# A change to a kernel

A Trainium2 kernel in Tile. Each change is traced through the code before it is run; then its result is given, and at the end why.

## The inputs

From the reference program:

~~~python
D_MODEL = 1024
BATCH = 1
SEQ = 1024
DEPTH = 2
DEC_BATCH = 1
DEC_SEQ = 64
PAST_LEN = 512
CHUNK = 64
N_MIXERS = 2
N_ATTN_LAYERS = (DEPTH + 1) // 2
N_SSM_LAYERS = DEPTH // 2
N_HEADS = 16
N_KV_HEADS = 4
HEAD_DIM = D_MODEL // N_HEADS
Q_PER_KV = N_HEADS // N_KV_HEADS
QKV_DIM = (N_HEADS + 2 * N_KV_HEADS) * HEAD_DIM
ROT_DIM = HEAD_DIM // 4
ROPE_THETA = 500000.0
WINDOW = 128
BAND_CHUNKS = WINDOW // CHUNK
GROUP_SIZE = 16
N_GROUPS = D_MODEL // GROUP_SIZE
STATE_DIM = 64
D_FF = 2816
CONV_WIDTH = 3
NORM_EPS = 1e-6
NEG_INF = -1e30
kernel_name = 'swa_sink_s5_convffn_stream_step'
_drawn_inputs = setup_inputs
def setup_inputs(seed: int = 0) -> dict:
    key = jax.random.key(seed)
    ks = iter(jax.random.split(key, 40))
    f32 = jnp.float32
    def nrm(shape, scale=1.0):
        return jax.random.normal(next(ks), shape, f32) * scale
    na, ns = N_ATTN_LAYERS, N_SSM_LAYERS
    win_rows = min(WINDOW, PAST_LEN)
    lam_im = jnp.pi * jnp.arange(STATE_DIM, dtype=f32)[None, None, :] + nrm((ns, N_GROUPS, STATE_DIM), 0.01)
    return {
        'x_prompt': nrm((BATCH, SEQ, D_MODEL)),
        'x_sample': nrm((DEC_BATCH, DEC_SEQ, D_MODEL)),
        'cache_k': nrm((na, DEC_BATCH, win_rows, N_KV_HEADS, HEAD_DIM)),
        'cache_v': nrm((na, DEC_BATCH, win_rows, N_KV_HEADS, HEAD_DIM)),
        'state_ssm_re': nrm((ns, DEC_BATCH, N_GROUPS, STATE_DIM), 0.5),
        'state_ssm_im': nrm((ns, DEC_BATCH, N_GROUPS, STATE_DIM), 0.5),
        'cache_conv': nrm((DEPTH, DEC_BATCH, CONV_WIDTH - 1, 2 * D_FF)),
        'g_pre_mix': 1.0 + nrm((DEPTH, D_MODEL), 0.05),
        'g_post_mix': 1.0 + nrm((DEPTH, D_MODEL), 0.05),
        'g_pre_ffn': 1.0 + nrm((DEPTH, D_MODEL), 0.05),
        'g_post_ffn': 1.0 + nrm((DEPTH, D_MODEL), 0.05),
        'w_qkv': nrm((na, D_MODEL, QKV_DIM), D_MODEL ** -0.5),
        'b_qkv': nrm((na, QKV_DIM), 0.02),
        'attn_sinks': nrm((na, N_HEADS), 0.5),
        'w_o': nrm((na, D_MODEL, D_MODEL), D_MODEL ** -0.5),
        'b_o': nrm((na, D_MODEL), 0.02),
        'ssm_lam_re': -0.5 + nrm((ns, N_GROUPS, STATE_DIM), 0.01),
        'ssm_lam_im': lam_im,
        'ssm_log_dt': jax.random.uniform(next(ks), (ns, N_GROUPS), f32, math.log(1e-3), math.log(1e-1)),
        'ssm_b_re': nrm((ns, N_GROUPS, STATE_DIM, GROUP_SIZE), (2 * GROUP_SIZE) ** -0.5),
        'ssm_b_im': nrm((ns, N_GROUPS, STATE_DIM, GROUP_SIZE), (2 * GROUP_SIZE) ** -0.5),
        'ssm_c_re': nrm((ns, N_GROUPS, GROUP_SIZE, STATE_DIM), (2 * STATE_DIM) ** -0.5),
        'ssm_c_im': nrm((ns, N_GROUPS, GROUP_SIZE, STATE_DIM), (2 * STATE_DIM) ** -0.5),
        'ssm_d': nrm((ns, D_MODEL)),
        'w_glu': nrm((ns, D_MODEL, 2 * D_MODEL), D_MODEL ** -0.5),
        'b_glu': nrm((ns, 2 * D_MODEL), 0.02),
        'w_up': nrm((DEPTH, D_MODEL, 2 * D_FF), D_MODEL ** -0.5),
        'conv_w': nrm((DEPTH, CONV_WIDTH, 2 * D_FF), CONV_WIDTH ** -0.5),
        'conv_b': nrm((DEPTH, 2 * D_FF), 0.02),
        'w_down': nrm((DEPTH, D_FF, D_MODEL), D_FF ** -0.5),
    }
def setup_inputs(seed=0):
    import zlib
    import numpy as np
    out = dict(_drawn_inputs(seed))
    spreads = {}
    factors = {'attn_sinks': 8.0, 'ssm_lam_re': 15.91, 'b_glu': 3.101}
    for name, (base, spread) in spreads.items():
        noise = np.random.default_rng([zlib.crc32(name.encode()), seed]).standard_normal(out[name].shape)
        drawn = base * np.exp(spread * noise) if base else spread * noise
        out[name] = jnp.asarray(drawn.astype(out[name].dtype))
    for name, factor in factors.items():
        out[name] = (out[name] * factor).astype(out[name].dtype)
    return out
~~~

## The kernel

This version passes the check below. Parts that the changes do not touch are left out, as marked.

~~~python
import os
import math
from contextlib import ExitStack
import concourse.bass as bass
import concourse.tile as tile
from concourse import mybir
from concourse._compat import with_exitstack
F32 = mybir.dt.float32
F32R = mybir.dt.float32r
I32 = mybir.dt.int32
AF = mybir.ActivationFunctionType
ALU = mybir.AluOpType
AX = mybir.AxisListType
P = 128
D = 1024
KD = 8
SEQ, DEC, PAST = 1024, 64, 512
T = SEQ + DEC
BLK = [(0, 384), (384, 384), (768, 320)]
DFF = 2816
KF = DFF // P
MAGIC = 0x5F3759DF
AHEAD = 2
NC_ = 137
OBC, OCC, OTB = 128, 320, 576
PRM = 852
class Core:
    def __init__(self, ctx, tc, a):
        self.ctx, self.tc, self.nc, self.a = ctx, tc, tc.nc, a
        nc = self.nc
        pool = lambda n, **k: ctx.enter_context(tc.tile_pool(name=n, bufs=1, **k))
# ... lines 32 to 42 left out
        self.wts = pool("wts")
        self.blk = pool("blk")
        self.yp = pool("yp")
        self.tmp = pool("tmp")
        self.small = pool("small")
        self.ps = pool("ps", space=bass.MemoryType.PSUM)
        self.dram = pool("dr", space=bass.MemoryType.DRAM)
        jp = self.col_minus_row()
        self.ident = self.const.tile([P, P], F32, name="ident")
        nc.vector.tensor_scalar(self.ident, jp, 0.0, None, op0=ALU.is_equal)
        self.ones = self.const.tile([P, 1], F32, name="ones")
        nc.vector.memset(self.ones, 1.0 / D)
        pp = a["pp"]
        self.pp = self.const.tile([P, pp.shape[1]], F32, name="ppt")
        nc.gpsimd.dma_start(self.pp, pp)
        self.nsnk = self.const.tile([P, 8], F32, name="nsnk")
        nc.vector.tensor_scalar(self.nsnk, self.pp[:, PPO["snk"]:PPO["snk"] + 8], -1.0, None, op0=ALU.mult)
    def col_minus_row(self):
        jp = self.t4([P, P], "jp", I32)
        self.nc.gpsimd.iota(jp, pattern=[[1, P]], base=0, channel_multiplier=-1)
        return jp
    def bt(self, pool, b, name, dt=F32):
        n = BLK[b][1]
        if b < 2:
            return pool.tile([P, KD, n], dt, name=name, tag=pool.name + "A", bufs=4 if pool is self.blk else 2)
        return pool.tile([P, KD, n], dt, name=name, tag=pool.name + "B", bufs=2 if pool is self.blk else 1)
    def t4(self, shape, name, dt=F32):
        return self.tmp.tile(shape, dt, name=name, tag="t4", bufs=4)
    def big(self, shape, name, dt=F32R):
        return self.wts.tile(shape, dt, name=name, tag="big", bufs=6)
    def pt(self, shape, name):
        return self.prep.tile(shape, F32, name=name, tag="pt", bufs=4)
    def mm_ps(self, name="mm"):
        return self.ps.tile([P, 512], F32, name=name, tag="mm", bufs=6)
    def sm_ps(self, name="sm"):
        return self.ps.tile([P, 512], F32, name=name, tag="sm", bufs=2)
    @staticmethod
    def staged(units, lag=1):
        live = []
        for u in units + [None] * 8:
            if u is not None:
                live.append(u)
            for v in list(reversed(live)):
                if next(v, StopIteration) is StopIteration:
                    live.remove(v)
    @staticmethod
    def tail_order(n, k):
        return [(m, b) for m in range(n - k) for b in range(3)] + [(m, b) for b in range(3) for m in range(n - k, n)]
    def unit(self, src):
        while len(self.wsrc) and len(self.ready) < 1 + AHEAD:
            x = self.wsrc.pop(0)
            self.ready.append((x, self.load_unit(x)))
        x, w = self.ready.pop(0)
        assert x is src or x == src, "order of use"
        return w
    def load_unit(self, src):
        nc = self.nc
        raw = self.wts.tile([P, D], F32, name="raw", bufs=2)
        ap = self.a[src[0]]
        for i in src[1:]:
            ap = ap[i]
        nc.sync.dma_start(raw, ap)
        w = self.big([P, 2, D], "whl")
        nc.scalar.activation(w[:, 0], raw, AF.Copy)
        nc.vector.tensor_sub(w[:, 1], raw, w[:, 0].bitcast(F32))
        return w
    def mm3(self, out, w, sl, xh, xl, start, stop):
        nc = self.nc
        nc.tensor.matmul(out, w[:, 0, sl], xl, start=start, stop=False)
        nc.tensor.matmul(out, w[:, 0, sl], xh, start=False, stop=False)
        nc.tensor.matmul(out, w[:, 1, sl], xh, start=False, stop=stop)
    def rstd(self, src, n):
        nc = self.nc
        sq = []
        for q in range(4):
            sq.append(self.t4([P, 2, n], "sq"))
            nc.scalar.activation(sq[q], src[:, 2 * q:2 * q + 2], AF.Square)
            if q % 2:
                (nc.gpsimd if q == 1 else nc.vector).tensor_add(sq[q - 1], sq[q - 1], sq[q])
        acc = sq[0]
        nc.vector.tensor_add(acc, acc, sq[2])
        nt = (n + P - 1) // P
        st = self.sm_ps("st")
        for i in range(nt):
            w = min(P, n - i * P)
            for h in range(2):
                nc.tensor.matmul(st[:w, i:i + 1], acc[:, h, i * P:i * P + w], self.ones, start=h == 0, stop=h == 1)
        v = self.small.tile([P, 4, 3], F32, name="nv", bufs=3)
        if n % P:
            nc.vector.memset(v, 1.0)
        hx, r, t = v[:, 1, :nt], v[:, 2, :nt], v[:, 3, :nt]
        for s, e, w in ((0, n // P, P), (n // P, nt, n % P)):
            if e > s:
                nc.vector.tensor_scalar(v[:w, 0, s:e], st[:w, s:e], 1e-6, None, op0=ALU.add)
        x = v[:, 0, :nt]
        nc.vector.tensor_scalar(hx, x, -0.5, None, op0=ALU.mult)
        ri = r.bitcast(I32)
        nc.vector.tensor_scalar(ri, x.bitcast(I32), 1, None, op0=ALU.logical_shift_right)
        nc.vector.tensor_scalar(ri, ri, -1.0, float(MAGIC), op0=ALU.mult, op1=ALU.add)
        for _ in range(3):
            nc.vector.tensor_mul(t, r, r)
            nc.vector.tensor_mul(t, t, hx)
            nc.vector.scalar_tensor_tensor(r, t, 1.5, r, op0=ALU.add, op1=ALU.mult)
        pr = self.sm_ps("pr")
        for i in range(nt):
            w = min(P, n - i * P)
            nc.tensor.transpose(pr[:, i * P:i * P + w], r[:w, i:i + 1].to_broadcast([w, P]), self.ident[:w, :w])
        return pr
    def pre_norm(self, xt, b, g, split=True):
        nc = self.nc
        n = BLK[b][1]
        pr = self.rstd(xt, n)
        if not split:
            h = self.bt(self.blk, b, "h")
            for k in range(KD):
                nc.vector.scalar_tensor_tensor(h[:, k], xt[:, k], g[:, k:k + 1], pr[:, :n], op0=ALU.mult, op1=ALU.mult)
            return h
        hh, hl = self.bt(self.blk, b, "hh", F32R), self.bt(self.blk, b, "hl", F32R)
        for q in range(4):
            t = self.t4([P, 2, n], "nt")
            for k in range(2):
                nc.vector.scalar_tensor_tensor(t[:, k], xt[:, 2 * q + k], g[:, 2 * q + k:2 * q + k + 1], pr[:, :n],
                                               op0=ALU.mult, op1=ALU.mult)
            nc.scalar.activation(hh[:, 2 * q:2 * q + 2], t, AF.Copy)
            nc.vector.tensor_sub(hl[:, 2 * q:2 * q + 2], t, hh[:, 2 * q:2 * q + 2].bitcast(F32))
        return hh, hl
    def post_norm(self, y, b, g, xsrc):
        nc = self.nc
        n = BLK[b][1]
        pr = self.rstd(y, n)
        for q in range(4):
            xl = self.t4([P, 2, n], "xl")
            nc.gpsimd.dma_start(xl, xsrc[:, 2 * q:2 * q + 2])
            for k in range(2 * q, 2 * q + 2):
                nc.vector.scalar_tensor_tensor(y[:, k], y[:, k], g[:, k:k + 1], pr[:, :n], op0=ALU.mult, op1=ALU.mult)
            (nc.gpsimd if q < 2 else nc.vector).tensor_add(y[:, 2 * q:2 * q + 2], y[:, 2 * q:2 * q + 2], xl)
    def ffn(self, i, h, after, side=None):
        nc, tc, a = self.nc, self.tc, self.a
        off = PPO
        cw = lambda j, m: self.pp[:, off["cw"] + (i * 3 + j) * 44 + m:off["cw"] + (i * 3 + j) * 44 + m + 1]
        cb = lambda m: self.pp[:, off["cb"] + i * 44 + m:off["cb"] + i * 44 + m + 1]
        y = [None] * 3
        cst = self.small.tile([P, 44, 2, 2], F32, name="cst", bufs=1)
        def up_tile(m):
            w = self.unit(("w_up", i, m))
            u = self.t4([P, T + 4], "u")
            nc.vector.memset(u[:, 0:2], 0.0)
            c0 = off["cc"] + (i * 44 + m) * 2
            nc.vector.tensor_copy(u[:, SEQ + 2:SEQ + 4], self.pp[:, c0:c0 + 2])
            for b, (t0, n) in enumerate(BLK):
                ps = self.mm_ps()
                for k in range(KD):
                    self.mm3(ps[:, :n], w, slice(k * P, (k + 1) * P), h[b][0][:, k], h[b][1][:, k], k == 0, k == KD - 1)
                np_ = min(n, SEQ - t0)
                nc.scalar.activation(u[:, t0 + 2:t0 + 2 + np_], ps[:, :np_], AF.Copy)
                if np_ < n:
                    nc.scalar.activation(u[:, SEQ + 4:], ps[:, np_:n], AF.Copy)
            nc.vector.tensor_copy(cst[:, m], bass.AP(tensor=u.tensor, offset=u[:, SEQ:SEQ + 2].offset,
                                                     ap=[u.ap[0], [T + 2 - SEQ, 2], [1, 2]]))
            t = self.t4([P, T + 2], "t")
            nc.vector.tensor_scalar(t, u[:, 0:T + 2], cw(0, m), cb(m), op0=ALU.mult, op1=ALU.add)
            nc.vector.scalar_tensor_tensor(t, u[:, 1:T + 3], cw(1, m), t, op0=ALU.mult, op1=ALU.add)
            nc.vector.scalar_tensor_tensor(t, u[:, 2:T + 4], cw(2, m), t, op0=ALU.mult, op1=ALU.add)
            return t
        def g_tile(f):
            ta = up_tile(f)
            nc.scalar.activation(ta, ta, AF.Gelu_apprx_tanh)
            tb = up_tile(KF + f)
            nc.vector.tensor_mul(ta[:, :SEQ], ta[:, :SEQ], tb[:, :SEQ])
            nc.vector.tensor_mul(ta[:, SEQ + 2:], ta[:, SEQ + 2:], tb[:, SEQ + 2:])
            gp = self.big([P, 2, T], "g")
            for s, d, n in ((0, 0, SEQ), (SEQ + 2, SEQ, DEC)):
                nc.scalar.activation(gp[:, 0, d:d + n], ta[:, s:s + n], AF.Copy)
                nc.vector.tensor_sub(gp[:, 1, d:d + n], ta[:, s:s + n], gp[:, 0, d:d + n].bitcast(F32))
            return gp
        def down(c, gs, last):
            ws = [self.unit(("w_down", i, 2 * c + k)) for k in range(2)]
            def part(b):
                t0, n = BLK[b]
                if c == 0:
                    y[b] = self.bt(self.yp, b, "y")
                for m in range(KD):
                    ps = self.mm_ps()
                    for k in range(2):
                        self.mm3(ps[:, :n], ws[k], slice(m * P, (m + 1) * P), gs[k][:, 0, t0:t0 + n], gs[k][:, 1, t0:t0 + n],
                                 k == 0, k == 1)
                    if c == 0:
                        nc.scalar.activation(y[b][:, m], ps[:, :n], AF.Copy)
                    else:
                        nc.vector.tensor_add(y[b][:, m], y[b][:, m], ps[:, :n])
                if last:
                    after(b, y[b])
            for b in range(3):
                part(b)
        prev = None
        for c in range(KF // 2):
            gs = []
            for k in range(2):
                gs.append(g_tile(2 * c + k))
                for _ in range(2):
                    if side is not None:
                        next(side, None)
            if prev is not None:
                down(c - 1, prev, False)
            prev = gs
        nc.gpsimd.dma_start(a["o_conv"][i], cst.rearrange("p m s j -> p (m s j)"))
        down(KF // 2 - 1, prev, True)
    def attention(self, h, after):
        nc, tc, a = self.nc, self.tc, self.a
        off = PPO
        with tc.tile_pool(name="at", bufs=1) as ap:
            kT = ap.tile([P, 2, T + P], F32, name="kT")
            vt = ap.tile([P, 10, 2 * P], F32, name="vt")
            cs = [self.t4([P, T], f"cs{i}") for i in range(2)]
            bv = ap.tile([P, 2 * P], F32, name="bv")
            for i in range(2):
                nc.gpsimd.dma_start(cs[i], a["rope"][:, i])
            nc.gpsimd.dma_start(bv, a["b_v"].to_broadcast([P, 2 * P]))
            nc.gpsimd.dma_start(kT[:, :, T:], a["cache_k"])
            nc.gpsimd.dma_start(vt[:, 9], a["cache_v"])
            swap = [i + 8 if i < 8 else i - 8 if i < 16 else i for i in range(32)]
            q = [None] * 3
            def rope_tile(m, dst):
                w = self.unit(("w_qk", m))
                for b, (t0, n) in enumerate(BLK):
                    ps = self.mm_ps()
                    for k in range(KD):
                        self.mm3(ps[:, :n], w, slice(k * P, (k + 1) * P), h[b][0][:, k], h[b][1][:, k], k == 0, k == KD - 1)
                    x = self.t4([P, 2, n], "rx")
                    bc = off["bqkv"] + m
                    nc.scalar.activation(x[:, 0], ps[:, :n], AF.Identity, bias=self.pp[:, bc:bc + 1])
                    nc.vector.stream_shuffle(x[:, 1], x[:, 0], swap)
                    nc.gpsimd.tensor_mul(x[:, 1], x[:, 1], cs[1][:, t0:t0 + n])
                    nc.vector.tensor_mul(x[:, 0], x[:, 0], cs[0][:, t0:t0 + n])
                    nc.vector.tensor_add(dst(b), x[:, 0], x[:, 1])
            for p in range(2):
                rope_tile(8 + p, lambda b: kT[:, p, BLK[b][0]:BLK[b][0] + BLK[b][1]])
            wv = [self.unit(("w_v", i)) for i in range(2)]
            for tt in range(9):
                b = min(tt // 3, 2)
                o = tt * P - BLK[b][0] if tt < 8 else BLK[2][1] - P
                ps = self.mm_ps()
                for k in range(KD):
                    w, s = wv[k // 4], slice((k % 4) * 256, (k % 4) * 256 + 256)
                    hh, hl = h[b][0][:, k, o:o + P], h[b][1][:, k, o:o + P]
                    nc.tensor.matmul(ps[:, :256], hl, w[:, 0, s], start=k == 0, stop=False)
                    nc.tensor.matmul(ps[:, :256], hh, w[:, 0, s], start=False, stop=False)
                    nc.tensor.matmul(ps[:, :256], hh, w[:, 1, s], start=False, stop=k == KD - 1)
                nc.vector.tensor_add(vt[:, tt], bv, ps[:, :256])
            for p in range(2):
                nc.gpsimd.dma_start(a["o_kp"][:, p], kT[:, p, SEQ - P:SEQ])
                nc.gpsimd.dma_start(a["o_ks"][:, p, :64], kT[:, p, T + 64:])
                nc.gpsimd.dma_start(a["o_ks"][:, p, 64:], kT[:, p, SEQ:T])
            nc.gpsimd.dma_start(a["o_vp"], vt[:, 7])
            nc.gpsimd.dma_start(a["o_vs"][:64], vt[64:, 9])
            nc.gpsimd.dma_start(a["o_vs"][64:], vt[64:, 8])
            for b in range(3):
                q[b] = self.bt(self.yp, b, "q")
# ... lines 301 to 303 left out
            def scores(c, p):
# ... lines 305 to 331 left out
                s4 = self.small.tile([P, 5, 4], F32, name="s4", bufs=3)
# ... lines 333 to 369 left out
                if oh[b] is None:
                    oh[b] = self.bt(self.blk, b, "oh", F32R), self.bt(self.blk, b, "ol", F32R)
                oo = [x[:, p * 4:p * 4 + 4, t0:t0 + 64] for x in oh[b]]
                pr = po[:, :256].rearrange("d (j q) -> d j q", j=4)
                nc.scalar.activation(oo[0], pr, AF.Copy)
                nc.vector.tensor_sub(oo[1], pr, oo[0].bitcast(F32))
            self.staged([scores(c, p) for c in range(17) for p in range(2)])
        y = [None] * 3
        ws = {}
        for m, b in self.tail_order(KD, 5):
            t0, n = BLK[b]
            if True:
                if m not in ws:
                    ws[m] = self.unit(("w_o", m))
                w = ws[m]
                if m == 0:
                    y[b] = self.bt(self.yp, b, "y")
                ps = self.mm_ps()
                for k in range(KD):
                    self.mm3(ps[:, :n], w, slice(k * P, (k + 1) * P), oh[b][0][:, k], oh[b][1][:, k], k == 0, k == KD - 1)
                nc.scalar.activation(y[b][:, m], ps[:, :n], AF.Identity, bias=self.pp[:, off["bo"] + m:off["bo"] + m + 1])
                if m == KD - 1:
                    after(b, y[b])
    def ssm_setup(self):
        nc, a = self.nc, self.a
        NG = 64
        self.prm = self.dram.tile([P, NG, PRM], F32, name="prm")
        self.kd = self.dram.tile([NG * 32, 15, 16], F32, name="kd")
        self.sd = self.dram.tile([P, NG, 2, 16], F32, name="sd")
        self.cf = self.const.tile([P, 5, NG], F32, name="cf")
        self.sg = self.const.tile([P, 2], F32, name="sg")
        nc.vector.memset(self.sg[:64, 0:1], -1.0)
        nc.vector.memset(self.sg[64:, 0:1], 1.0)
        nc.vector.memset(self.sg[:64, 1:2], 1.0)
        nc.vector.memset(self.sg[64:, 1:2], -1.0)
    def ssm_small(self):
        nc, a = self.nc, self.a
        V = nc.vector
        NG = 64
        ta, tb = self.pt([P, 17, NG], "sa"), self.pt([P, 17, NG], "sb")
        pw = [self.pt([P, NG, 16], f"pw{i}") for i in range(2)]
        nc.gpsimd.dma_start(ta[:, 0:3], a["s_lam"])
        lr, li = ta[:, 0], ta[:, 1]
        T1, T2, T3, T4_ = (tb[:, 13 + i] for i in range(4))
        ts = lambda o, i, s1, o1, s2=None, o2=None: V.tensor_scalar(o, i, s1, s2, op0=o1, **({"op1": o2} if o2 is not None else {}))
        MUL, ADD, SUB = ALU.mult, ALU.add, ALU.subtract
        def exp(out, x):
            big = 12582912.0 + 127.0
            ts(T1, x, 1.4426950408889634, MUL, big, ADD)
            ts(T2, T1, big, SUB)
            V.scalar_tensor_tensor(T3, T2, -0.693145751953125, x, op0=MUL, op1=ADD)
            V.scalar_tensor_tensor(T3, T2, -1.42860677e-6, T3, op0=MUL, op1=ADD)
            V.tensor_scalar(T1.bitcast(I32), T1.bitcast(I32), 23, None, op0=ALU.logical_shift_left)
            ts(T2, T3, 1.0 / 40320, MUL)
            for k in range(7, 0, -1):
                V.scalar_tensor_tensor(T2, T2, 1.0 / math.factorial(k), T3, op0=ADD, op1=MUL)
            V.scalar_tensor_tensor(out, T2, 1.0, T1, op0=ADD, op1=MUL)
        dt, mag, ang, sn, cs = (ta[:, 3 + i] for i in range(5))
# ... lines 428 to 450 left out
        pr, pi = pw
# ... lines 452 to 495 left out
    def ssm_chunk(self, q):
        nc, a = self.nc, self.a
        G = nc.vector
# ... lines 499 to 505 left out
        bc = self.prep.tile([P, 4, 160], F32, name="bc")
        pw = self.prep.tile([P, 4, 2, 16], F32, name="pw")
        nc.gpsimd.dma_start(pw, self.sd[:, gs])
        nc.gpsimd.dma_start(bc[:, :, 0:80], a["s_bc"][:, gs])
        bs, bw, ca, cb = (bc[:, :, 16 * i:16 * i + 16] for i in range(4))
        bb, b2, nb, na = bc[:, :, 80:112], bc[:, :, 112:128], bc[:, :, 128:144], bc[:, :, 144:160]
        t1 = self.pt([P, 2, 4, P], "t1")
        tmp = t1[:, 0]
# ... lines 514 to 526 left out
        pp = self.pt([P, 4, 2, P], "pp")
# ... lines 528 to 538 left out
        kt = self.prep.tile([P, P + 16], F32, name="kt")
# ... lines 540 to 579 left out
    def ssm_toeplitz(self, q):
        nc = self.nc
        tl, tp = self.pt([P, 8, P], "tl"), self.pt([P, 8, P], "tp")
        kd = self.kd
        for s in range(8):
            src = bass.AP(tensor=kd.tensor, offset=kd[8 * q * 32:8 * q * 32 + 1, 7 - s].offset, ap=[[240, 16], [7680, 8], [1, P]])
            dst = tl.rearrange("(j s) g f -> j s g f", s=8)[:, s]
            nc.gpsimd.dma_start(dst, src)
        nc.scalar.activation(tp.rearrange("p g (i t) -> p g i t", i=16), tl.rearrange("p g (t i) -> p g i t", i=16), AF.Copy)
        nc.gpsimd.dma_start(self.prm[:, 8 * q:8 * q + 8, 0:P], tp)
    def ssm_prep(self):
        self.prep_ctx = self.tc.tile_pool(name="prep", bufs=1)
        self.prep = self.prep_ctx.__enter__()
        self.ssm_small()
        yield
        for q in range(16):
            self.ssm_chunk(q)
            yield
            if q % 2 == 1:
                self.ssm_toeplitz(q // 2)
                yield
    def ssm_norm(self, xt, b, g):
        nc = self.nc
        t0, n = BLK[b]
        if b == 0:
            self.hd = self.dram.tile([D, 8, NC_], F32, name="hd")
        c0 = t0 // 8
        segs = [(0, n, 0)] if b < 2 else [(0, 256, 0), (256, 320, 33)]
        nb = 48 if b < 2 else 41
        pr = self.rstd(xt, n)
        for q in range(4):
            t = self.t4([P, 2, 8, nb], "nt")
            for k in range(2):
                kk = 2 * q + k
                for u, v, c in segs:
                    nc.vector.scalar_tensor_tensor(t[:, k, :, c:c + (v - u) // 8].rearrange("p s c -> p c s"),
                                                   xt[:, kk, u:v].rearrange("p (c s) -> p c s", s=8), g[:, kk:kk + 1],
                                                   pr[:, u:v].rearrange("p (c s) -> p c s", s=8), op0=ALU.mult, op1=ALU.mult)
                if b == 2:
                    nc.gpsimd.memset(t[:, k, :, 32:33], 0.0)
                nc.gpsimd.dma_start(self.hd[kk * P:kk * P + P, :, c0:c0 + nb], t[:, k])
    def ssm(self, after):
        nc, tc, a = self.nc, self.tc, self.a
        off = PPO
        self.prep_ctx.__exit__(None, None, None)
        U = []
        yd = self.dram.tile([D, 8, NC_], F32, name="yd")
        zh, zl = [None] * 3, [None] * 3
        with tc.tile_pool(name="ss", bufs=1) as sp:
            for i, ng in enumerate((22, 22, 18, 2)):
                if i < 3:
                    u = self.yp.tile([P, ng, NC_], F32, name="U", tag="ypA" if i < 2 else "ypB", bufs=2 if i < 2 else 1)
                else:
                    u = sp.tile([P, ng, NC_], F32, name="U3")
                o = sum((22, 22, 18, 2)[:i])
                nc.gpsimd.dma_start(u, self.hd[o * 16:(o + ng) * 16].rearrange("(g j) s c -> (j s) g c", j=16))
                U += [u[:, g] for g in range(ng)]
            h0 = sp.tile([P, 64], F32, name="h0")
            nc.gpsimd.dma_start(h0, a["s_h0"])
            fin = sp.tile([P, 2, 64, 2], F32, name="fin")
            ys = [None]
            def batch(q):
                pm = self.big([P, 2, PRM], "pm", F32)
                nc.sync.dma_start(pm, self.prm[:, 2 * q:2 * q + 2])
                cos, sin = pm[:, :, OTB:OTB + 138], pm[:, :, OTB + 138:OTB + 276]
                p1, p2 = ([self.mm_ps("p1"), self.mm_ps("p2")])
                v2 = lambda x: x[:, 0:2 * NC_].rearrange("p (g c) -> p g c", g=2)
                for e in range(2):
                    nc.tensor.matmul(v2(p1)[:, e], pm[:, e, OBC:OBC + P], U[2 * q + e], start=True, stop=True)
                    nc.tensor.matmul(v2(p2)[:, e], pm[:, e, OBC + 64:OBC + 192], U[2 * q + e], start=True, stop=True)
                wk = sp.tile([P, 2, 274], F32, name="wk", bufs=3)
# ... lines 651 to 655 left out
                gt = sp.tile([P, 3, 2, 138], F32, name="gt", bufs=3)
# ... lines 657 to 698 left out
            ps = self.sm_ps("fps")
            nc.tensor.matmul(ps[:, :P], perm, fin[:, 1].rearrange("p g s -> p (g s)"), start=True, stop=True)
            fo = sp.tile([P, P], F32, name="fo")
            nc.vector.tensor_add(fo, fin[:, 0].rearrange("p g s -> p (g s)"), ps[:, :P])
            nc.gpsimd.dma_start(a["o_st"], fo)
        y = [None] * 3
        ws = {}
        for m, b in self.tail_order(KD, 2):
            t0, n = BLK[b]
            if True:
                if m not in ws:
                    ws[m] = self.unit(("w_glu", m)), self.unit(("w_glu", m + KD))
                wa, wb = ws[m]
                if m == 0:
                    y[b] = self.bt(self.yp, b, "y")
                pa, pb = self.mm_ps("pa"), self.mm_ps("pb")
                for ps, w in ((pb, wb), (pa, wa)):
                    for k in range(KD):
                        self.mm3(ps[:, :n], w, slice(k * P, (k + 1) * P), zh[b][:, k], zl[b][:, k], k == 0, k == KD - 1)
                sg = self.t4([P, n], "sg")
                bg = off["bglu"] + m
                nc.scalar.activation(sg, pb[:, :n], AF.Sigmoid, bias=self.pp[:, bg + 8:bg + 9])
                nc.vector.scalar_tensor_tensor(y[b][:, m], pa[:, :n], self.pp[:, bg:bg + 1], sg, op0=ALU.add, op1=ALU.mult)
                if m == KD - 1:
                    after(b, y[b])
PPO = {}
def pp_layout():
    o = 0
    for n, w in (("g", 64), ("snk", 8), ("bqkv", 10), ("bo", 8), ("ssmd", 8), ("bglu", 16), ("cw", 2 * 3 * 44), ("cb", 88), ("cc", 176)):
        PPO[n] = o
        o += w
    return o
PPW = pp_layout()
# ... lines 732 to 748 left out
    unit = lambda w: np.ascontiguousarray(w.reshape(KD, P, -1, P).transpose(2, 1, 0, 3)).reshape(-1, P, D)
# ... lines 750 to 759 left out
    rope = np.zeros((2, 64, 2, T), np.float32)
# ... lines 761 to 769 left out
    st = lambda u, v: np.concatenate([u, v], 0)
# ... lines 771 to 776 left out
OUTS = {"o_y": (P, KD, T), "o_conv": (2, P, 176), "o_kp": (P, 2, P), "o_ks": (P, 2, P), "o_vp": (P, 256), "o_vs": (P, 256), "o_st": (P, P)}
def build(tc, a):
    nc = tc.nc
    with ExitStack() as ctx:
        c = Core(ctx, tc, a)
        g = lambda j: c.pp[:, PPO["g"] + j * 8:PPO["g"] + j * 8 + 8]
        cols = lambda v: [v[:, :, t0:t0 + n] for t0, n in BLK]
        xin = cols(a["x"])
        xd = [c.dram.tile([P, KD, T], F32, name=f"x{i}") for i in range(3)]
        h = []
        for b in range(3):
            xt = c.bt(c.yp, b, "y")
            nc.gpsimd.dma_start(xt, xin[b])
            h.append(c.pre_norm(xt, b, g(0)))
        c.ssm_setup()
        def then(post, xs, xo, pre):
            nxt = [None] * 3
            def f(b, y):
                c.post_norm(y, b, g(post), xs[b])
                nc.gpsimd.dma_start(xo[b], y)
                if pre == 4:
                    c.ssm_norm(y, b, g(pre))
                elif pre is not None:
                    nxt[b] = c.pre_norm(y, b, g(pre))
            return f, nxt
        f, n1 = then(1, xin, cols(xd[0]), 2)
        c.attention(h, f)
        side = c.ssm_prep()
        f, _ = then(3, cols(xd[0]), cols(xd[1]), 4)
        c.ffn(0, n1, f, side)
        for _ in side:
            pass
        f, n2 = then(5, cols(xd[1]), cols(xd[2]), 6)
        c.ssm(f)
        f, _ = then(7, cols(xd[2]), cols(a["o_y"]), None)
        c.ffn(1, n2, f)
def kernel(**inputs):
    import numpy as np
    import concourse.bacc as _bacc
    from concourse.bass_utils import run_bass_kernel_spmd as _run
    arr = host_inputs(inputs)
    nc = _bacc.Bacc("TRN2", target_bir_lowering=False, num_devices=1)
    a = {k: nc.dram_tensor("in_" + k, v.shape, F32, kind="ExternalInput").ap() for k, v in arr.items()}
    for k, s in OUTS.items():
        a[k] = nc.dram_tensor("out_" + k, s, F32, kind="ExternalOutput").ap()
    with tile.TileContext(nc) as tc:
        build(tc, a)
    r = _run(nc, [{"in_" + k: v for k, v in arr.items()}], core_ids=[0]).results[0]
    y = np.ascontiguousarray(r["out_o_y"].transpose(1, 0, 2).reshape(D, T).T)
    kk = lambda n: np.ascontiguousarray(r[n].transpose(2, 1, 0)).reshape(1, 1, P, 4, 64)
    vv = lambda n: r[n].reshape(1, 1, P, 4, 64)
    st = lambda h, j: np.ascontiguousarray(r["out_o_st"].reshape(2, 64, 64, 2)[h, :, :, j].T)[None, None]
    cv = r["out_o_conv"].reshape(2, P, 44, 2, 2).transpose(3, 0, 4, 2, 1).reshape(2, 2, 1, 2, 5632)
    return (y[None, :SEQ], y[None, SEQ:], kk("out_o_kp"), vv("out_o_vp"), kk("out_o_ks"), vv("out_o_vs"),
            st(0, 0), st(1, 0), st(0, 1), st(1, 1), cv[0], cv[1])
~~~

## The check

Each version is built for the chip and then run in the instruction-level simulator with its race detector on. The run must end, and the outputs must be finite and agree with the reference within bounds. A version can fail by a data race, a semaphore race, a deadlock, NaN or inf, wrong values, a read of memory that it has not written, or a refusal by the build. The simulator fills memory that was never written with NaN and refuses most reads of bytes that still belong to an earlier tile. Tile gives a tile its slot at its first write; tiles of one tag take their slots in the order in which the code first writes them, while other ready work may be reordered; a deadlock over slots is found when the kernel is built. The race detector takes semaphore waits and drains, with what follows from them, as order. Queue order serves between TensorE's matmuls and transposes, except in the row-tile case below; on another engine it does not order a compute instruction's write after an earlier compute instruction's read, whatever the distance. It also counts as data races, when nothing orders them, two engines on one PSUM bank and 32-partition quadrant, reads included; two matmuls from different row tiles of one tiling mode into one bank and quadrant; and two Pool instructions in which different Q7 cores both read or both write the same 16 partitions, the cores being counted from each operand's start partition. A wait on an engine's compute instruction covers its earlier compute instructions. Most reads of SBUF or PSUM bytes last written under another tensor's name are refused, padding included.

## Change 1, to the kernel above

~~~diff
--- before.py
+++ after.py
@@ -1,6 +1,6 @@
 import os
 import math
-from contextlib import ExitStack
+from contextlib import ExitStack, contextmanager
 import concourse.bass as bass
 import concourse.tile as tile
 from concourse import mybir
@@ -67,11 +67,17 @@
             return pool.tile([P, KD, n], dt, name=name, tag=pool.name + "A", bufs=4 if pool is self.blk else 2)
         return pool.tile([P, KD, n], dt, name=name, tag=pool.name + "B", bufs=2 if pool is self.blk else 1)
     def t4(self, shape, name, dt=F32):
-        return self.tmp.tile(shape, dt, name=name, tag="t4", bufs=4)
+        return self.tmp.tile(shape, dt, name=name, tag="t4", bufs=5)
     def big(self, shape, name, dt=F32R):
         return self.wts.tile(shape, dt, name=name, tag="big", bufs=6)
+    @contextmanager
+    def boundary(self):
+        with self.tc.tile_pool(name="bd", bufs=1) as self.bd:
+            yield
+    def n2(self, n, name):
+        return self.bd.tile([P, 2, n], F32, name=name, tag="n2", bufs=6)
     def pt(self, shape, name):
-        return self.prep.tile(shape, F32, name=name, tag="pt", bufs=4)
+        return self.prep.tile(shape, F32, name=name, tag="pt", bufs=3)
     def mm_ps(self, name="mm"):
         return self.ps.tile([P, 512], F32, name=name, tag="mm", bufs=6)
     def sm_ps(self, name="sm"):
@@ -111,72 +117,68 @@
         nc.tensor.matmul(out, w[:, 0, sl], xl, start=start, stop=False)
         nc.tensor.matmul(out, w[:, 0, sl], xh, start=False, stop=False)
         nc.tensor.matmul(out, w[:, 1, sl], xh, start=False, stop=stop)
-    def rstd(self, src, n):
+    def rstd(self, src, n, extra=False):
         nc = self.nc
         sq = []
         for q in range(4):
-            sq.append(self.t4([P, 2, n], "sq"))
+            sq.append(self.n2(n, "sq"))
             nc.scalar.activation(sq[q], src[:, 2 * q:2 * q + 2], AF.Square)
             if q % 2:
                 (nc.gpsimd if q == 1 else nc.vector).tensor_add(sq[q - 1], sq[q - 1], sq[q])
         acc = sq[0]
         nc.vector.tensor_add(acc, acc, sq[2])
-        nt = (n + P - 1) // P
+        cuts = [(c, min(c + P, n)) for c in range(0, n, P)] + ([(n - P, n)] if extra else [])
         st = self.sm_ps("st")
-        for i in range(nt):
-            w = min(P, n - i * P)
+        for i, (c, e) in enumerate(cuts):
             for h in range(2):
-                nc.tensor.matmul(st[:w, i:i + 1], acc[:, h, i * P:i * P + w], self.ones, start=h == 0, stop=h == 1)
-        v = self.small.tile([P, 4, 3], F32, name="nv", bufs=3)
+                nc.tensor.matmul(st[:e - c, i:i + 1], acc[:, h, c:e], self.ones, start=h == 0, stop=h == 1)
+        nt = len(cuts)
+        v = self.small.tile([P, 4, 4], F32, name="nv", bufs=4)
+        x, hx, r, t = (v[:, i, :nt] for i in range(4))
         if n % P:
             nc.vector.memset(v, 1.0)
-        hx, r, t = v[:, 1, :nt], v[:, 2, :nt], v[:, 3, :nt]
-        for s, e, w in ((0, n // P, P), (n // P, nt, n % P)):
-            if e > s:
-                nc.vector.tensor_scalar(v[:w, 0, s:e], st[:w, s:e], 1e-6, None, op0=ALU.add)
-        x = v[:, 0, :nt]
-        nc.vector.tensor_scalar(hx, x, -0.5, None, op0=ALU.mult)
+            k = n // P
+            nc.vector.tensor_scalar(x[:, :k], st[:, :k], 1e-6, None, op0=ALU.add)
+            nc.vector.tensor_scalar(x[:n % P, k:k + 1], st[:n % P, k:k + 1], 1e-6, None, op0=ALU.add)
+            if extra:
+                nc.vector.tensor_scalar(x[:, k + 1:], st[:, k + 1:nt], 1e-6, None, op0=ALU.add)
+        else:
+            nc.vector.tensor_scalar(x, st[:, :nt], 1e-6, None, op0=ALU.add)
         ri = r.bitcast(I32)
         nc.vector.tensor_scalar(ri, x.bitcast(I32), 1, None, op0=ALU.logical_shift_right)
+        nc.vector.tensor_scalar(hx, x, -0.5, None, op0=ALU.mult)
         nc.vector.tensor_scalar(ri, ri, -1.0, float(MAGIC), op0=ALU.mult, op1=ALU.add)
         for _ in range(3):
             nc.vector.tensor_mul(t, r, r)
             nc.vector.tensor_mul(t, t, hx)
             nc.vector.scalar_tensor_tensor(r, t, 1.5, r, op0=ALU.add, op1=ALU.mult)
         pr = self.sm_ps("pr")
-        for i in range(nt):
-            w = min(P, n - i * P)
-            nc.tensor.transpose(pr[:, i * P:i * P + w], r[:w, i:i + 1].to_broadcast([w, P]), self.ident[:w, :w])
-        return pr
-    def pre_norm(self, xt, b, g, split=True):
+        for i, (c, e) in enumerate(cuts[:(n + P - 1) // P]):
+            w = e - c
+            nc.tensor.transpose(pr[:, c:e], r[:w, i:i + 1].to_broadcast([w, P]), self.ident[:w, :w])
+        return pr, r
+    def pre_norm(self, xt, b, g, rb, extra=False):
         nc = self.nc
-        n = BLK[b][1]
-        pr = self.rstd(xt, n)
-        if not split:
-            h = self.bt(self.blk, b, "h")
-            for k in range(KD):
-                nc.vector.scalar_tensor_tensor(h[:, k], xt[:, k], g[:, k:k + 1], pr[:, :n], op0=ALU.mult, op1=ALU.mult)
-            return h
+        t0, n = BLK[b]
         hh, hl = self.bt(self.blk, b, "hh", F32R), self.bt(self.blk, b, "hl", F32R)
-        for q in range(4):
-            t = self.t4([P, 2, n], "nt")
-            for k in range(2):
-                nc.vector.scalar_tensor_tensor(t[:, k], xt[:, 2 * q + k], g[:, 2 * q + k:2 * q + k + 1], pr[:, :n],
-                                               op0=ALU.mult, op1=ALU.mult)
-            nc.scalar.activation(hh[:, 2 * q:2 * q + 2], t, AF.Copy)
-            nc.vector.tensor_sub(hl[:, 2 * q:2 * q + 2], t, hh[:, 2 * q:2 * q + 2].bitcast(F32))
-        return hh, hl
+        for k in range(KD):
+            gk = g[:, k:k + 1]
+            nc.scalar.activation(hh[:, k], xt[:, k], AF.Copy, scale=gk)
+            nc.vector.scalar_tensor_tensor(hl[:, k], xt[:, k], gk, hh[:, k].bitcast(F32), op0=ALU.mult, op1=ALU.subtract)
+        pr, r = self.rstd(xt, n, extra)
+        nc.scalar.activation(rb[:, t0:t0 + n], pr[:, :n], AF.Copy)
+        return hh, hl, r
     def post_norm(self, y, b, g, xsrc):
         nc = self.nc
         n = BLK[b][1]
-        pr = self.rstd(y, n)
+        pr, _ = self.rstd(y, n)
         for q in range(4):
-            xl = self.t4([P, 2, n], "xl")
+            xl = self.n2(n, "xl")
             nc.gpsimd.dma_start(xl, xsrc[:, 2 * q:2 * q + 2])
             for k in range(2 * q, 2 * q + 2):
                 nc.vector.scalar_tensor_tensor(y[:, k], y[:, k], g[:, k:k + 1], pr[:, :n], op0=ALU.mult, op1=ALU.mult)
-            (nc.gpsimd if q < 2 else nc.vector).tensor_add(y[:, 2 * q:2 * q + 2], y[:, 2 * q:2 * q + 2], xl)
-    def ffn(self, i, h, after, side=None):
+            (nc.gpsimd if q % 2 else nc.vector).tensor_add(y[:, 2 * q:2 * q + 2], y[:, 2 * q:2 * q + 2], xl)
+    def ffn(self, i, h, rb, after, side=None):
         nc, tc, a = self.nc, self.tc, self.a
         off = PPO
         cw = lambda j, m: self.pp[:, off["cw"] + (i * 3 + j) * 44 + m:off["cw"] + (i * 3 + j) * 44 + m + 1]
@@ -194,13 +196,13 @@
                 for k in range(KD):
                     self.mm3(ps[:, :n], w, slice(k * P, (k + 1) * P), h[b][0][:, k], h[b][1][:, k], k == 0, k == KD - 1)
                 np_ = min(n, SEQ - t0)
-                nc.scalar.activation(u[:, t0 + 2:t0 + 2 + np_], ps[:, :np_], AF.Copy)
+                nc.vector.tensor_mul(u[:, t0 + 2:t0 + 2 + np_], rb[:, t0:t0 + np_], ps[:, :np_])
                 if np_ < n:
-                    nc.scalar.activation(u[:, SEQ + 4:], ps[:, np_:n], AF.Copy)
+                    nc.vector.tensor_mul(u[:, SEQ + 4:], rb[:, SEQ:], ps[:, np_:n])
             nc.vector.tensor_copy(cst[:, m], bass.AP(tensor=u.tensor, offset=u[:, SEQ:SEQ + 2].offset,
                                                      ap=[u.ap[0], [T + 2 - SEQ, 2], [1, 2]]))
             t = self.t4([P, T + 2], "t")
-            nc.vector.tensor_scalar(t, u[:, 0:T + 2], cw(0, m), cb(m), op0=ALU.mult, op1=ALU.add)
+            nc.scalar.activation(t, u[:, 0:T + 2], AF.Identity, bias=cb(m), scale=cw(0, m))
             nc.vector.scalar_tensor_tensor(t, u[:, 1:T + 3], cw(1, m), t, op0=ALU.mult, op1=ALU.add)
             nc.vector.scalar_tensor_tensor(t, u[:, 2:T + 4], cw(2, m), t, op0=ALU.mult, op1=ALU.add)
             return t
@@ -237,26 +239,30 @@
         prev = None
         for c in range(KF // 2):
             gs = []
+            f_ = 2 * c
             for k in range(2):
                 gs.append(g_tile(2 * c + k))
-                for _ in range(2):
+                for _ in range(1 if f_ + k < 3 else 2):
                     if side is not None:
                         next(side, None)
             if prev is not None:
                 down(c - 1, prev, False)
             prev = gs
         nc.gpsimd.dma_start(a["o_conv"][i], cst.rearrange("p m s j -> p (m s j)"))
-        down(KF // 2 - 1, prev, True)
-    def attention(self, h, after):
+        if side is not None:
+            for _ in side:
+                pass
+        with self.boundary():
+            down(KF // 2 - 1, prev, True)
+    def attention(self, h, rb, after):
         nc, tc, a = self.nc, self.tc, self.a
         off = PPO
         with tc.tile_pool(name="at", bufs=1) as ap:
             kT = ap.tile([P, 2, T + P], F32, name="kT")
             vt = ap.tile([P, 10, 2 * P], F32, name="vt")
-            cs = [self.t4([P, T], f"cs{i}") for i in range(2)]
-            bv = ap.tile([P, 2 * P], F32, name="bv")
-            for i in range(2):
-                nc.gpsimd.dma_start(cs[i], a["rope"][:, i])
+            cs = self.big([P, 2, T], "cs", F32)
+            bv = self.t4([P, 2 * P], "bv")
+            nc.gpsimd.dma_start(cs, a["rope"])
             nc.gpsimd.dma_start(bv, a["b_v"].to_broadcast([P, 2 * P]))
             nc.gpsimd.dma_start(kT[:, :, T:], a["cache_k"])
             nc.gpsimd.dma_start(vt[:, 9], a["cache_v"])
@@ -270,10 +276,11 @@
                         self.mm3(ps[:, :n], w, slice(k * P, (k + 1) * P), h[b][0][:, k], h[b][1][:, k], k == 0, k == KD - 1)
                     x = self.t4([P, 2, n], "rx")
                     bc = off["bqkv"] + m
-                    nc.scalar.activation(x[:, 0], ps[:, :n], AF.Identity, bias=self.pp[:, bc:bc + 1])
+                    nc.vector.tensor_mul(x[:, 0], rb[:, t0:t0 + n], ps[:, :n])
+                    nc.scalar.activation(x[:, 0], x[:, 0], AF.Identity, bias=self.pp[:, bc:bc + 1])
                     nc.vector.stream_shuffle(x[:, 1], x[:, 0], swap)
-                    nc.gpsimd.tensor_mul(x[:, 1], x[:, 1], cs[1][:, t0:t0 + n])
-                    nc.vector.tensor_mul(x[:, 0], x[:, 0], cs[0][:, t0:t0 + n])
+                    nc.gpsimd.tensor_mul(x[:, 1], x[:, 1], cs[:, 1, t0:t0 + n])
+                    nc.vector.tensor_mul(x[:, 0], x[:, 0], cs[:, 0, t0:t0 + n])
                     nc.vector.tensor_add(dst(b), x[:, 0], x[:, 1])
             for p in range(2):
                 rope_tile(8 + p, lambda b: kT[:, p, BLK[b][0]:BLK[b][0] + BLK[b][1]])
@@ -288,7 +295,8 @@
                     nc.tensor.matmul(ps[:, :256], hl, w[:, 0, s], start=k == 0, stop=False)
                     nc.tensor.matmul(ps[:, :256], hh, w[:, 0, s], start=False, stop=False)
                     nc.tensor.matmul(ps[:, :256], hh, w[:, 1, s], start=False, stop=k == KD - 1)
-                nc.vector.tensor_add(vt[:, tt], bv, ps[:, :256])
+                i = tt - 3 * b if tt < 8 else 3
+                nc.vector.scalar_tensor_tensor(vt[:, tt], ps[:, :256], h[b][2][:, i:i + 1], bv, op0=ALU.mult, op1=ALU.add)
             for p in range(2):
                 nc.gpsimd.dma_start(a["o_kp"][:, p], kT[:, p, SEQ - P:SEQ])
                 nc.gpsimd.dma_start(a["o_ks"][:, p, :64], kT[:, p, T + 64:])
@@ -376,20 +384,21 @@
             self.staged([scores(c, p) for c in range(17) for p in range(2)])
         y = [None] * 3
         ws = {}
-        for m, b in self.tail_order(KD, 5):
-            t0, n = BLK[b]
-            if True:
-                if m not in ws:
-                    ws[m] = self.unit(("w_o", m))
-                w = ws[m]
-                if m == 0:
-                    y[b] = self.bt(self.yp, b, "y")
-                ps = self.mm_ps()
-                for k in range(KD):
-                    self.mm3(ps[:, :n], w, slice(k * P, (k + 1) * P), oh[b][0][:, k], oh[b][1][:, k], k == 0, k == KD - 1)
-                nc.scalar.activation(y[b][:, m], ps[:, :n], AF.Identity, bias=self.pp[:, off["bo"] + m:off["bo"] + m + 1])
-                if m == KD - 1:
-                    after(b, y[b])
+        with self.boundary():
+            for m, b in self.tail_order(KD, 5):
+                t0, n = BLK[b]
+                if True:
+                    if m not in ws:
+                        ws[m] = self.unit(("w_o", m))
+                    w = ws[m]
+                    if m == 0:
+                        y[b] = self.bt(self.yp, b, "y")
+                    ps = self.mm_ps()
+                    for k in range(KD):
+                        self.mm3(ps[:, :n], w, slice(k * P, (k + 1) * P), oh[b][0][:, k], oh[b][1][:, k], k == 0, k == KD - 1)
+                    nc.scalar.activation(y[b][:, m], ps[:, :n], AF.Identity, bias=self.pp[:, off["bo"] + m:off["bo"] + m + 1])
+                    if m == KD - 1:
+                        after(b, y[b])
     def ssm_setup(self):
         nc, a = self.nc, self.a
         NG = 64
@@ -406,7 +415,7 @@
         nc, a = self.nc, self.a
         V = nc.vector
         NG = 64
-        ta, tb = self.pt([P, 17, NG], "sa"), self.pt([P, 17, NG], "sb")
+        ta, tb = self.pt([P, 17, NG], "sa"), self.t4([P, 17, NG], "sb")
         pw = [self.pt([P, NG, 16], f"pw{i}") for i in range(2)]
         nc.gpsimd.dma_start(ta[:, 0:3], a["s_lam"])
         lr, li = ta[:, 0], ta[:, 1]
@@ -597,7 +606,9 @@
             yield
             if q % 2 == 1:
                 self.ssm_toeplitz(q // 2)
-                yield
+                if q < 15:
+                    yield
+        self.prep_ctx.__exit__(None, None, None)
     def ssm_norm(self, xt, b, g):
         nc = self.nc
         t0, n = BLK[b]
@@ -606,7 +617,7 @@
         c0 = t0 // 8
         segs = [(0, n, 0)] if b < 2 else [(0, 256, 0), (256, 320, 33)]
         nb = 48 if b < 2 else 41
-        pr = self.rstd(xt, n)
+        pr, _ = self.rstd(xt, n)
         for q in range(4):
             t = self.t4([P, 2, 8, nb], "nt")
             for k in range(2):
@@ -621,8 +632,7 @@
     def ssm(self, after):
         nc, tc, a = self.nc, self.tc, self.a
         off = PPO
-        self.prep_ctx.__exit__(None, None, None)
-        U = []
+        U, late = [], []
         yd = self.dram.tile([D, 8, NC_], F32, name="yd")
         zh, zl = [None] * 3, [None] * 3
         with tc.tile_pool(name="ss", bufs=1) as sp:
@@ -632,14 +642,18 @@
                 else:
                     u = sp.tile([P, ng, NC_], F32, name="U3")
                 o = sum((22, 22, 18, 2)[:i])
-                nc.gpsimd.dma_start(u, self.hd[o * 16:(o + ng) * 16].rearrange("(g j) s c -> (j s) g c", j=16))
+                hv = self.hd[o * 16:(o + ng) * 16].rearrange("(g j) s c -> (j s) g c", j=16)
+                nc.gpsimd.dma_start(u[:, :, :96], hv[:, :, :96])
+                late.append((u, hv))
                 U += [u[:, g] for g in range(ng)]
+            for u, hv in late:
+                nc.gpsimd.dma_start(u[:, :, 96:], hv[:, :, 96:])
             h0 = sp.tile([P, 64], F32, name="h0")
             nc.gpsimd.dma_start(h0, a["s_h0"])
             fin = sp.tile([P, 2, 64, 2], F32, name="fin")
             ys = [None]
             def batch(q):
-                pm = self.big([P, 2, PRM], "pm", F32)
+                pm = self.big([P, 2, PRM], "pm", F32) if q >= 6 else self.blk.tile([P, 2, PRM], F32, name="pm", tag="blkA" if q % 3 < 2 else "blkB", bufs=4 if q % 3 < 2 else 2)
                 nc.sync.dma_start(pm, self.prm[:, 2 * q:2 * q + 2])
                 cos, sin = pm[:, :, OTB:OTB + 138], pm[:, :, OTB + 138:OTB + 276]
                 p1, p2 = ([self.mm_ps("p1"), self.mm_ps("p2")])
@@ -703,24 +717,25 @@
             nc.gpsimd.dma_start(a["o_st"], fo)
         y = [None] * 3
         ws = {}
-        for m, b in self.tail_order(KD, 2):
-            t0, n = BLK[b]
-            if True:
-                if m not in ws:
-                    ws[m] = self.unit(("w_glu", m)), self.unit(("w_glu", m + KD))
-                wa, wb = ws[m]
-                if m == 0:
-                    y[b] = self.bt(self.yp, b, "y")
-                pa, pb = self.mm_ps("pa"), self.mm_ps("pb")
-                for ps, w in ((pb, wb), (pa, wa)):
-                    for k in range(KD):
-                        self.mm3(ps[:, :n], w, slice(k * P, (k + 1) * P), zh[b][:, k], zl[b][:, k], k == 0, k == KD - 1)
-                sg = self.t4([P, n], "sg")
-                bg = off["bglu"] + m
-                nc.scalar.activation(sg, pb[:, :n], AF.Sigmoid, bias=self.pp[:, bg + 8:bg + 9])
-                nc.vector.scalar_tensor_tensor(y[b][:, m], pa[:, :n], self.pp[:, bg:bg + 1], sg, op0=ALU.add, op1=ALU.mult)
-                if m == KD - 1:
-                    after(b, y[b])
+        with self.boundary():
+            for m, b in self.tail_order(KD, 2):
+                t0, n = BLK[b]
+                if True:
+                    if m not in ws:
+                        ws[m] = self.unit(("w_glu", m)), self.unit(("w_glu", m + KD))
+                    wa, wb = ws[m]
+                    if m == 0:
+                        y[b] = self.bt(self.yp, b, "y")
+                    pa, pb = self.mm_ps("pa"), self.mm_ps("pb")
+                    for ps, w in ((pb, wb), (pa, wa)):
+                        for k in range(KD):
+                            self.mm3(ps[:, :n], w, slice(k * P, (k + 1) * P), zh[b][:, k], zl[b][:, k], k == 0, k == KD - 1)
+                    sg = self.t4([P, n], "sg")
+                    bg = off["bglu"] + m
+                    nc.scalar.activation(sg, pb[:, :n], AF.Sigmoid, bias=self.pp[:, bg + 8:bg + 9])
+                    nc.vector.scalar_tensor_tensor(y[b][:, m], pa[:, :n], self.pp[:, bg:bg + 1], sg, op0=ALU.add, op1=ALU.mult)
+                    if m == KD - 1:
+                        after(b, y[b])
 PPO = {}
 def pp_layout():
     o = 0
@@ -784,32 +799,35 @@
         xin = cols(a["x"])
         xd = [c.dram.tile([P, KD, T], F32, name=f"x{i}") for i in range(3)]
         h = []
-        for b in range(3):
-            xt = c.bt(c.yp, b, "y")
-            nc.gpsimd.dma_start(xt, xin[b])
-            h.append(c.pre_norm(xt, b, g(0)))
+        rb = c.t4([P, T], "rb")
+        with c.boundary():
+            for b in range(3):
+                xt = c.bt(c.yp, b, "y")
+                for q in range(4):
+                    nc.gpsimd.dma_start(xt[:, 2 * q:2 * q + 2], xin[b][:, 2 * q:2 * q + 2])
+                h.append(c.pre_norm(xt, b, g(0), rb, b == 2))
         c.ssm_setup()
         def then(post, xs, xo, pre):
             nxt = [None] * 3
+            rb = []
             def f(b, y):
                 c.post_norm(y, b, g(post), xs[b])
                 nc.gpsimd.dma_start(xo[b], y)
                 if pre == 4:
                     c.ssm_norm(y, b, g(pre))
                 elif pre is not None:
-                    nxt[b] = c.pre_norm(y, b, g(pre))
-            return f, nxt
-        f, n1 = then(1, xin, cols(xd[0]), 2)
-        c.attention(h, f)
-        side = c.ssm_prep()
-        f, _ = then(3, cols(xd[0]), cols(xd[1]), 4)
-        c.ffn(0, n1, f, side)
-        for _ in side:
-            pass
-        f, n2 = then(5, cols(xd[1]), cols(xd[2]), 6)
+                    if b == 0:
+                        rb.append(c.t4([P, T], "rb"))
+                    nxt[b] = c.pre_norm(y, b, g(pre), rb[0])
+            return f, nxt, rb
+        f, n1, r1 = then(1, xin, cols(xd[0]), 2)
+        c.attention(h, rb, f)
+        f, _, _ = then(3, cols(xd[0]), cols(xd[1]), 4)
+        c.ffn(0, n1, r1[0], f, c.ssm_prep())
+        f, n2, r2 = then(5, cols(xd[1]), cols(xd[2]), 6)
         c.ssm(f)
-        f, _ = then(7, cols(xd[2]), cols(a["o_y"]), None)
-        c.ffn(1, n2, f)
+        f, _, _ = then(7, cols(xd[2]), cols(a["o_y"]), None)
+        c.ffn(1, n2, r2[0], f)
 def kernel(**inputs):
     import numpy as np
     import concourse.bacc as _bacc
~~~

### Trace

1. Hunks in order.
- Import of `contextmanager`.
- `t4` goes from 4 to 5 slots and `pt` from 4 to 3. New pool `bd` has tag `n2`, 6 slots of up to [P,2,384].
- `rstd`: squares move to `n2`; a `cuts` list with an optional extra column; `nv` becomes [P,4,4] with 4 slots; `r` is returned.
- `pre_norm`: writes unnormalised `x*g` into `hh`/`hl` and the factor into `rb`.
- `post_norm`: `xl` moves to `n2`, and the engine choice changes.
- `ffn`: PSUM evacuation multiplies by `rb`; the first conv tap moves to ScalarE; `side` is drained inside; the last `down` sits in `boundary`.
- `attention`: `cs` moves to tag `big` and `bv` to `t4`; `rb` scales q and k, and `h[b][2]` scales v.
- The `w_o` and `w_glu` tails are wrapped in `boundary`.
- `ssm_small`: `sb` moves to `t4`. `ssm_prep` closes its own pool.
- `ssm`: U is loaded in two column ranges; `pm` for q<6 comes from the `blk` tags.
- `build`: `rb` is threaded through.

2. `rstd` by hand. For n=384, `cuts` are (0,128),(128,256),(256,384) and nt=3; the else branch writes all of `x`. For b=2 with extra, they are (0,128),(128,256),(256,320),(192,320). With k=2, `x[:, :2]`, `x[:64, 2:3]` and `x[:, 3:]` are written from `st[:, 3:4]`, and `memset(v, 1.0)` covers rows 64..127 of column 2. Without extra, nt=3 and the same writes suffice. Could the extra matmul clear another column's sum? Each column's h=0 and h=1 pair finishes before the next column starts. The Trainium skill's PSUM page says a first matmul clears bits, not data, and no earlier column accumulates again. The transposes use `cuts[:3]`, so columns 0..319 are each written once.

3. Algebra. `hh + hl` equals `x*g` to split precision: `activation(hh[:, k], xt[:, k], AF.Copy, scale=gk)`, then `x*gk - hh`. The row factor commutes with the matmul because it depends only on the token. `pr[:, c:e]` holds r per token on every partition, so `rb[:, t0:t0+n]` multiplies columns correctly. In `up_tile`, b=2 has t0=768 and np_=256. `u[:, 770:1026]` takes `rb[:, 768:1024]`, and `u[:, 1028:]` (64 wide) takes `rb[:, 1024:]` (64 wide). Columns 0..1 and 1026..1027 have their own writes, so u is complete before the taps. The cache columns are not scaled, which is right because they hold final u values.

4. v projection. tt=0: b=0, i=0. tt=5: b=1, i=2. tt=7: b=2, i=1. tt=8: o=320-128=192, i=3. The extra column is (192,320), the same tokens as `hh[:, k, 192:320]`. Token sits on the output partition there, so `h[b][2][:, i:i+1]` is the right per-partition scalar. There is one PSUM tensor input, with `bv` in SBUF, which is legal on VectorE.

5. `nv` lifetime. Three r views (b=0,1,2) stay live until the vt loop. No `rstd` runs between them and that loop, and there are 4 slots. Afterwards each `v` dies soon after its own `rstd`, or stays unread as `h[b][2]`. No cycle.

6. `t4` slots, 5. In attention, `rb` and `bv` are pinned, leaving 3 for `rx`. In ffn, `rb` is pinned and u, ta, u, tb fit in the other four. Does `sb` make a sixth? It is first written in `ssm_small`, after g_tile(0); its printed readers are in `ssm_small` and need no later `t4` tile, so it drains and the following u proceeds. `sb` is 17*64*4=4352 bytes, below the 4368 of u.
At the `w_glu` tail, `rb` is first written in `after(0, …)`, before the `sg` tiles of b=1's remaining m. That write needs only y[0], the sm PSUM slots and earlier work, so later `sg` tiles wait on it without a loop.

7. `pt` with 3 slots. `ssm_small` holds sa, pw0 and pw1: three. `ssm_chunk` shows t1 and pp; toeplitz shows tl and tp. Parts of these functions are left out; the printed allocations fit.

8. `big` with 6 slots. `cs` pins one. At the second `w_v` unit, wv0 is live and ready holds 3, so 4+1=5. In the `w_o` tail `cs` is dead after the q ropes, so those demands are unchanged. `cs` is [P,2,T]=8704 bytes, as is g; `a["rope"]` was indexed `[:, i]` into [P,T], so the whole has that shape.

9. `blk` tags for `pm`. q=0,1,3,4 take blkA (4 slots); q=2,5 take blkB (2 slots). 2*852*4=6816 bytes, under 10240. Occupants are ffn 0's hh/hl, last read by its final `up_tile`. Assuming `bt` names the tags from `pool.name`, they match. The zh/zl allocation is left out, and any later tile there waits only on batch readers.

10. Pools. All three squares-and-xl users (`pre_norm`, `post_norm`, `ssm_norm`) are reached only inside `boundary()`: build, the `w_o` tail after `at` closes, the last `down`, and the `w_glu` tail after `ss` closes. `ssm_prep` has 24 yields; 41 `next` calls exhaust it, and `prep` closes before `bd` opens. Nothing opens between, so nesting holds. In `n2`, four squares leave two slots and three squares die by `acc`; xl tiles follow in order.

11. U split. b=0 and b=1 write hd columns 0..47 and 48..95; b=2 writes 96..136. `u[:, :, :96]` and `u[:, :, 96:]` together cover 137. Slot reuse of ypA/ypB waits on y readers, all earlier in the program.

12. Space, padded to 32 bytes per partition: blk 4*12288+2*10240=69632; yp 34816; wts 2*4096+6*8704=60416; tmp 5*4384=21920; const shown 512+32+2592+32+1280+32=4480; small 704+256+288=1248. Base 192512.
With `at` (9728+10240=19968): 212480. With `ss` (1120+256+1024+6624+9984+512=19520): 212032. With `bd` (18432): 210944. With `prep` (13248+2560+512+576 = 16896): 209408.
The usable space is about 212,800, leaving about 350 in `at` and about 800 in `ss`. Lines of `__init__`, attention and ssm are left out, so an unseen tile could break this. Moving `bv` out of `at` is what makes the printed sum fit: 213504 otherwise.

13. Races on new accesses. `rb` is written by ScalarE and read by VectorE as a tracked tile; `x[:, 0]` is rewritten in place across VectorE then ScalarE under tracked dependences. `pr` is read by ScalarE into `rb`, serialised with TensorE on its bank. Pool adds all start at partition 0, so cores keep to their own partitions.

14. Weighing. No printed line fails. The riskiest new access is `h[b][2][:, 3:4]` for tt=8, closed by the appended cut `(n - P, n)` and `x[:, k + 1:]`. The remaining doubt is the SBUF margin of about 350 bytes with unseen lines, followed by an unseen `pt` or `t4` user. The forecast is a pass, with a space refusal as the main alternative.

Verdict before the run: it passes the check (chance of passing: 77 in 100).

### Result

The version passed the check.

## Why change 1 passed

A near version deadlocked:

~~~text
DeadlockException: Deadlock detected!
Tile bc_5008 (needed by I-5013, InstMemset from kernel.py::524) is waiting for a slot of tag 'bc' (without tag= or offset=, a tile's tag is its name) of pool 'prep' (bufs=1); all of that tag's slots are held by bc_4702.
Tile pw1_4291 (needed by I-4351, InstMemset from kernel.py::462) is waiting for a slot of tag 'pt' of pool 'prep' (bufs=3); all of that tag's slots are held by pw0_4290, sa_4288, sb_4289.
Tile raw_14362 (needed by I-14363, InstDMACopy from kernel.py::110) is waiting for a slot of tag 'raw' (without tag= or offset=, a tile's tag is its name) of pool 'wts' (bufs=2); all of that tag's slots are held by raw_14190, raw_14195.
[cut]
~~~

From that version to this one:

~~~diff
--- before.py
+++ after.py
@@ -416,5 +416,5 @@
         V = nc.vector
         NG = 64
-        ta, tb = self.pt([P, 17, NG], "sa"), self.pt([P, 17, NG], "sb")
+        ta, tb = self.pt([P, 17, NG], "sa"), self.t4([P, 17, NG], "sb")
         pw = [self.pt([P, NG, 16], f"pw{i}") for i in range(2)]
         nc.gpsimd.dma_start(ta[:, 0:3], a["s_lam"])
~~~

`ssm_small` is the place that the near version's message points to. Change 1 cuts `pt` to `bufs=3`, and the function needs four wide tiles at once: `sa`, `sb`, `pw0` and `pw1`. The scratch rows `T1` to `T4_` lie in `sb`, and `ta` carries `dt, mag, ang, sn, cs`.

The line that keeps it right is `self.t4([P, 17, NG], "sb")`. It leaves `sa`, `pw0` and `pw1` for the three `pt` slots. `sb` takes one of five `t4` slots, where `rb` is pinned and a g tile needs at most `ta`, `u` and `tb` together. Its 4352 bytes fit the 4368-byte tile that `u` already needs.

The near version differs only in that line, with `sb` from `self.pt`. Its message says so: `pw1_4291` waits for tag `pt`, `bufs=3`, all held by `pw0_4290`, `sa_4288`, `sb_4289`. A tile gets its slot at its first write, and the three holders are likely still needed by instructions that come after or depend on `pw1`. The `bc` and `raw` entries are likely consequences of that stall; the cut message does not show the chain.

The deciding rule, slots per tag against tiles live together, comes from the code and the message.

On a chip. No chip run of this version is shown, and a pass in the simulator leaves that open.

The trace in hindsight. The forecast was right. Step 7 decided it: three `pt` tiles in `ssm_small` against three slots; step 6 supplied the other half by placing `sb` in `t4`. These sums of step 12 recount: 192512 base, 212480 with `at`, 212032 with `ss`, against about 212,800; the 24 yields and 41 `next` calls of step 10 hold too. Steps 6, 7, 9 and 12 rested partly on left-out lines of `ssm_small`, `ssm_chunk`, `attention`, `ssm` and `__init__`; the pass settles for this build the margin of about 350 bytes and the unseen `pt` or `t4` users. The trace named these as the remaining doubt, but did not say that `sb` left in `pt` would have been a fourth live tile.

To carry over. When a change lowers a tag's `bufs`, count the tiles of that tag that one function keeps live together, and check that any tile moved to another tag finds a free slot there at its first write.
